# A change to a kernel

A Trainium2 kernel in Tile. Each change is traced through the code before it is run; then its result is given, and at the end why.

## The inputs

From the reference program:

~~~python
D_MODEL = 1024
BATCH = 1
SEQ = 512
DEPTH = 1
N_HEADS = 16
HEAD_DIM = 64
N_KV = 4
HPG = N_HEADS // N_KV
ATTN_DIM = N_HEADS * HEAD_DIM
KV_DIM = N_KV * HEAD_DIM
CMP_BLOCK = 32
CMP_STRIDE = 16
CMP_HIDDEN = 256
SEL_BLOCK = 64
N_SEL = 16
WINDOW = 512
Q_BLOCK = 128
FORCE_BONUS = 1e4
LRU_WIDTH = 1024
LRU_BLOCKS = 16
LRU_BW = LRU_WIDTH // LRU_BLOCKS
CONV_W = 4
LRU_C = 8.0
D_FF = -(-8 * D_MODEL // 768) * 256
IN_DIM = ATTN_DIM + 6 * KV_DIM + 3 * N_HEADS + 2 * LRU_WIDTH + 2 * D_MODEL
EPS = 1e-6
DEPTH_2 = 2
CHUNK = 64
QBLK = 128
POOL_WIDTH = D_MODEL
POOL_GROUPS = 4
POOL_GROUP = POOL_WIDTH // POOL_GROUPS
POOL_WINDOWS = (2, 4, 8, 16)
DIFF_QK_DIM = 128
DIFF_V_DIM = 2 * DIFF_QK_DIM
DIFF_HEADS = D_MODEL // DIFF_V_DIM
DIFF_QK_WIDTH = DIFF_HEADS * 2 * DIFF_QK_DIM
DIFF_V_WIDTH = DIFF_HEADS * DIFF_V_DIM
ROT_DIM = DIFF_QK_DIM // 4
ROPE_THETA = 500000.0
N_BRANCHES = 2
IN_WIDTH = POOL_WIDTH + 2 * DIFF_QK_WIDTH + DIFF_V_WIDTH + N_BRANCHES * D_MODEL
def setup_inputs(seed=0):
    out = dict(first_inputs(seed))
    for name, value in second_inputs(seed + 1).items():
        if name != "x":
            out[name + "_2"] = value
    return out
def setup_inputs(seed=0):
    import zlib
    import numpy as np
    out = dict(_drawn_inputs(seed))
    spreads = {}
    factors = {'norm1_g': 4.325,
     'q_norm_g': 8.0,
     'k_norm_g': 8.0,
     'cmp_pos_k': 8.0,
     'cmp_b1_k': 8.0,
     'cmp_b2_k': 21.795,
     'cmp_b1_v': 23.353,
     'cmp_b2_v': 8.0,
     'lru_ba': 8.0,
     'lru_bi': 8.0,
     'norm2_g': 3.099,
     'norm1_g_2': 2.991,
     'q_norm_g_2': 7.037,
     'k_norm_g_2': 6.734,
     'lam_k1_2': 3.096,
     'subln_g_2': 35.154,
     'pool_scale_2': 5.596,
     'norm2_g_2': 3.45}
    for name, (base, spread) in spreads.items():
        noise = np.random.default_rng([zlib.crc32(name.encode()), seed]).standard_normal(out[name].shape)
        drawn = base * np.exp(spread * noise) if base else spread * noise
        out[name] = __import__('jax').numpy.asarray(drawn.astype(out[name].dtype))
    for name, factor in factors.items():
        out[name] = (out[name] * factor).astype(out[name].dtype)
    return out
~~~

## The kernel

This version passes the check below. Parts that the changes do not touch are left out, as marked.

~~~python
import math
from contextlib import ExitStack
import numpy as np
import concourse.bass as bass
import concourse.tile as tile
from concourse import mybir
from concourse.masks import make_identity
from concourse._compat import with_exitstack
F32 = mybir.dt.float32
F32R = mybir.dt.float32r
I32 = mybir.dt.int32
AF = mybir.ActivationFunctionType
OP = mybir.AluOpType
PSUM = bass.MemoryType.PSUM
DRAM = bass.MemoryType.DRAM
P = 128
T = 512
NT = T // P
D = 1024
KC = D // P
FF = 2816
FC = FF // P
EPS = 1e-6
BIG = 1e30
GELU_C = math.sqrt(2.0 / math.pi)
SLOPES = [float(s) for s in np.power(2.0, -8.0 * np.arange(1, 17) / 16).astype(np.float32)]
COLS = {}
ROWS = {}
def _layout(table, items):
    o = 0
    for name, n in items:
        table[name] = (o, n)
        o += n
    return o
NCOL = _layout(COLS, [
    ("g1", 8), ("g2", 8), ("cw", 32), ("cb", 8), ("ba", 8), ("bi", 8), ("lam", 8),
    ("posk", 16), ("posv", 16),
    ("g1_0", 8), ("g1_1", 8), ("g2_0", 8), ("g2_1", 8), ("sub_0", 2), ("sub_1", 2), ("ps_0", 8), ("ps_1", 8),
])
NROW = _layout(ROWS, [
    ("qg", 64), ("kg", 192), ("b2k", 64), ("b2v", 64),
    ("qg_0", 128), ("qg_1", 128), ("kg_0", 128), ("kg_1", 128),
])
POOL_W = (2, 4, 8, 16)
class Piece:
    def __init__(self, ap, n=1024, name=""):
        self.ap = ap
        self.name = name
        self.n = n
        self.f = self.H = self.L = None
class Prog:
    def __init__(self):
        self.steps = []
    def add(self, fn, pieces=()):
        self.steps.append((list(pieces), fn))
class HL:
    __slots__ = ("H", "L")
    def __init__(self, H, L):
        self.H = H
        self.L = L
@with_exitstack
def two_blocks(ctx: ExitStack, tc: tile.TileContext, I, out, dbg=None, upto=None, on_step=None):
    nc = tc.nc
    PE, ACT, DVE, POOL, SP = nc.tensor, nc.scalar, nc.vector, nc.gpsimd, nc.sync
    const = ctx.enter_context(tc.tile_pool(name="const", bufs=1))
    slots = ctx.enter_context(tc.tile_pool(name="slots", bufs=1))
    wpool = ctx.enter_context(tc.tile_pool(name="wpool", bufs=1))
    tmp = ctx.enter_context(tc.tile_pool(name="tmp", bufs=1))
    psum = ctx.enter_context(tc.tile_pool(name="psum", bufs=1, space=PSUM))
    dram = ctx.enter_context(tc.tile_pool(name="dram", bufs=1, space=DRAM))
    NS = 70
    uid = [0]
    def nm(s):
        uid[0] += 1
        return f"{s}{uid[0]}"
    def slot(dt=F32, n=512):
        return slots.tile([P, n], dt, tag="s" if n == 512 else "s2", name=nm("s"), bufs=NS if n == 512 else 1)
    def tp(shape, dt=F32, tag="tmp", bufs=2):
        return tmp.tile(shape, dt, tag=tag, name=nm(tag), bufs=bufs)
    def bank(tag, bufs, shape=(P, 512), dt=F32):
        return psum.tile(list(shape), dt, tag=tag, name=nm(tag), bufs=bufs)
    def gbank(shape=(P, 512)):
        return bank("g", 3, shape)
    def sbank(shape=(P, 512)):
        return bank("s", 2, shape)
    def tbank(shape=(P, 512)):
        return bank("t", 2, shape)
    def obank(shape=(P, 512)):
        return bank("o", 1, shape)
    def f32(ap):
        return ap.bitcast(F32)
    def mm(o, l, r, start, stop):
        PE.matmul(o, l, r, start=start, stop=stop, skip_group_check=True)
    def tt(o, a, b, op, eng=None):
        (eng or DVE).tensor_tensor(o, a, b, op)
    def stt(o, a, s, b, op0, op1):
        DVE.scalar_tensor_tensor(o, a, s, b, op0=op0, op1=op1)
    def ts(o, a, s1, op0, s2=None, op1=None):
        if op1 is None:
            DVE.tensor_scalar(o, a, s1, None, op0=op0)
        else:
            DVE.tensor_scalar(o, a, s1, s2, op0=op0, op1=op1)
    def act(o, a, f, **kw):
        ACT.activation(o, a, f, **kw)
    def rsqrt(o, v, n):
        t = tp([P, n], tag="rq", bufs=2)
        DVE.tensor_scalar(t.bitcast(I32), v.bitcast(I32), 1, None, op0=OP.logical_shift_right)
        DVE.tensor_scalar(o.bitcast(I32), t.bitcast(I32), -1.0, float(0x5F3759DF), op0=OP.mult, op1=OP.add)
        for _ in range(3):
            tt(t, o, o, OP.mult)
            stt(t, t, -0.5, v, OP.mult, OP.mult)
            stt(o, t, 1.5, o, OP.add, OP.mult)
    def split(o, src, eng=None):
        act(o.H, src, AF.Copy)
        tt(o.L, src, f32(o.H), OP.subtract, eng)
    def dump(name, ap):
        if dbg is not None and name in dbg:
            SP.dma_start(dbg[name], ap)
    cols = const.tile([P, NCOL], F32, name="cols")
    SP.dma_start(cols, I["cols"])
    rows = const.tile([P, NROW], F32, name="rows")
    def col(name, i=0):
        o, _ = COLS[name]
        return cols[:, o + i:o + i + 1]
    def row(name, a=0, n=None):
        o, m = ROWS[name]
        return rows[:, o + a:o + a + (n or m)]
    ident = const.tile([P, P], F32, name="ident")
    make_identity(nc, ident)
    ones = const.tile([P, P], F32, name="ones")
    POOL.memset(ones, 1.0)
    def load(name, shape):
        t = const.tile(list(shape), F32, name=name)
        SP.dma_start(t, I[name])
        return t
    WF, WH = 3, 3
    stream = []
    state = {"dma": 0, "split": 0, "cur": 0}
    def w_dma(upto_i):
        while state["dma"] < min(upto_i, len(stream)):
            p = stream[state["dma"]]
            p.f = wpool.tile([P, 1024], F32, tag="wf", name=nm("wf"), bufs=WF)
            SP.dma_start(p.f[:, :p.n], p.ap)
            state["dma"] += 1
    def w_split(upto_i, pool_l=False):
        while state["split"] < min(upto_i, len(stream)):
            i = state["split"]
            w_dma(i + 1)
            p = stream[i]
            h = wpool.tile([P, 1024], F32R, tag="wh", name=nm("wh"), bufs=WH)
            act(h[:, :p.n], p.f[:, :p.n], AF.Copy)
            l = wpool.tile([P, 1024], F32R, tag="wl", name=nm("wl"), bufs=WH)
            tt(l[:, :p.n], p.f[:, :p.n], f32(h)[:, :p.n], OP.subtract, POOL if pool_l else DVE)
            p.H, p.L = h, l
            state["split"] += 1
    prog = Prog()
    mode = {"pool_l": False}
    def emit():
        stream.clear()
        for pieces, _ in prog.steps:
            stream.extend(pieces)
        for n, (pieces, fn) in enumerate(prog.steps):
            if on_step:
                on_step(n, pieces[0].name if pieces else fn.__qualname__.split(".")[-1] if "lambda" not in fn.__qualname__ else
                        "L" + str(fn.__code__.co_firstlineno))
            if pieces:
                w_split(state["cur"] + len(pieces), mode["pool_l"])
                state["cur"] += len(pieces)
            fn()
            if pieces:
                for p in pieces:
                    p.f = p.H = p.L = None
                w_dma(state["cur"] + WF - 1)
                w_split(state["cur"] + 2, mode["pool_l"])
    def fm_blocks(ps, piece, blocks, first, last):
        n = len(blocks)
        for i, (b, x) in enumerate(blocks):
            c = slice(b * P, (b + 1) * P)
            mm(ps, piece.H[:, c], x.H, first and i == 0, False)
            mm(ps, piece.H[:, c], x.L, False, False)
            mm(ps, piece.L[:, c], x.H, False, last and i == n - 1)
    def fm_unit(piece, xs, evac):
        def fn():
            ps = gbank()
            fm_blocks(ps, piece, list(enumerate(xs)), True, True)
            evac(ps)
        prog.add(fn, [piece])
    def fm_pair(pa, pb, xs, ea, eb, between=None):
        def fn():
            x = list(enumerate(xs))
            a, b = gbank(), gbank()
            fm_blocks(a, pa, x[:-1], True, False)
            fm_blocks(b, pb, x[:-1], True, False)
            fm_blocks(a, pa, x[-1:], False, True)
            fm_blocks(b, pb, x[-1:], False, True)
            if between:
                between()
            ea(a)
            eb(b)
        prog.add(fn, [pa, pb])
    def tm_unit(p0, p1, xs, part, last=None):
        W = {}
        def half(h):
            def fn():
                if h == 0:
                    W[0], W[1] = (p0.H, p0.L), (p1.H, p1.L)
                ps = gbank((P, 2, 256))
                for k in range(KC):
                    wH, wL = W[k // 4]
                    x = xs[k]
                    w = slice((k % 4) * 256, (k % 4 + 1) * 256)
                    for e in range(2):
                        t = 2 * h + e
                        c = slice(t * P, (t + 1) * P)
                        mm(ps[:, e, :], x.H[:, c], wH[:, w], k == 0 and e == 0, False)
                        mm(ps[:, e, :], x.H[:, c], wL[:, w], False, False)
                        mm(ps[:, e, :], x.L[:, c], wH[:, w], False, k == KC - 1 and e == 1)
                part(h, ps)
                if h == 1:
                    W.clear()
                    if last:
                        last()
            return fn
        return [lambda: prog.add(half(0), [p0, p1]), lambda: prog.add(half(1))]
    class Norm:
        pass
    def norm_begin():
        n = Norm()
        n.acc = None
        n.count = 0
        return n
    def scaled(x, gain):
        o = HL(slot(F32R), slot(F32R))
        act(o.H, x, AF.Copy, scale=gain)
        stt(o.L, x, gain, f32(o.H), OP.mult, OP.subtract)
        return o
    def norm_tile(n, k, x, gain):
        o = scaled(x, gain)
        if n.acc is None:
            n.acc = slot()
            tt(n.acc, x, x, OP.mult, POOL)
# ... lines 242 to 250 left out
    def tok_rstd(accs, width):
        ps = tbank()
        for t in range(NT):
            for i, a in enumerate(accs):
                mm(ps[:, t:t + 1], a[:, t * P:(t + 1) * P], ones[:, 0:1], i == 0, i == len(accs) - 1)
        v = tp([P, NT], tag="rv", bufs=2)
        ts(v, ps[:, :NT], 1.0 / width, OP.mult, EPS, OP.add)
        r = tp([P, NT], tag="rt", bufs=2)
        rsqrt(r, v, NT)
        return r
    def tok_bcast(r):
        ps = tbank()
        d = slot()
        for t in range(NT):
            c = slice(t * P, (t + 1) * P)
            ts(d[:, c], ident, r[:, t:t + 1], OP.mult)
            mm(ps[:, c], ones, d[:, c], True, True)
        o = slot()
        act(o, ps, AF.Copy)
        return o
    def norm_end(n):
        n.r = tok_rstd(n.acc if isinstance(n.acc, list) else [n.acc], D)
        n.bc = tok_bcast(n.r)
    def transpose(o, i):
        PE.transpose(o, i, ident)
    xs = [None] * KC
    X = [None] * KC
# ... lines 278 to 299 left out
    S = {}
    def consts_1():
        SP.dma_start(rows, I["rows"].to_broadcast([P, NROW]))
        S["kgq"] = const.tile([P, 3, 64], F32, name="kgq")
# ... lines 304 to 324 left out
        t = [const.tile([P, 8], F32, name=f"sp{i}") for i in range(7)]
# ... lines 326 to 339 left out
        S["A"] = const.tile([P, 8], F32, name="spA")
        ts(S["A"], t[6], -4.0, OP.mult)
        S["hA"] = const.tile([P, 8], F32, name="sphA")
        ts(S["hA"], t[6], -2.0, OP.mult)
        S["hba"] = const.tile([P, 16], F32, name="hba")
        ts(S["hba"], cols[:, COLS["ba"][0]:COLS["ba"][0] + 16], 0.5, OP.mult)
    def wsrc(name, i):
        return Piece(I[name][i], name=f"{name}{i}")
    KV = {"k": [None] * 4, "v": [None] * 4}
    def cmp_unit(c, j):
        def evac(ps):
            for g, lo in ((2 * j, 0), (2 * j + 1, 64)):
                a = slot()
                tt(a[lo:lo + 64, :], ps[lo:lo + 64, :], n1.bc[lo:lo + 64, :], OP.mult)
                if lo == 0:
                    act(a[64:128, 0:511], a[0:64, 1:512], AF.Copy)
                else:
                    act(a[0:64, 1:512], a[64:128, 0:511], AF.Copy)
                KV[c][g] = a
        return wsrc("wcmp", (0 if c == "k" else 2) + j), evac
    Z = {}
    def cmp_z(c):
        pos = cols[:, COLS["pos" + c][0]:COLS["pos" + c][0] + 16]
        zf = [slot() for _ in range(4)]
        for q in range(4):
            POOL.memset(zf[q].rearrange("p (l g n) -> p l g n", l=4, g=4)[:, :, :, 31:32], 0.0)
            for g in range(4):
# ... lines 367 to 371 left out
                tt(z, s, pos[:, 4 * q:4 * q + 4, None].to_broadcast([P, 4, 31]), OP.add, POOL)
        zz = []
        for q in range(4):
            o = HL(slot(F32R), slot(F32R))
            split(o, zf[q])
            zz.append(o)
        Z[c] = zz
        KV[c] = None
    def cmp_hidden(c):
        st = {}
        for q in range(4):
            pc = wsrc("w1" + c, q)
            def fn(q=q, pc=pc):
# ... lines 385 to 394 left out
                if q == 3:
                    x1 = tp([P, 256], tag="c1")
                    tt(x1, ps, S["b1"][:, 256 * "kv".index(c):256 * "kv".index(c) + 256], OP.add)
                    S["hid" + c] = gelu2(x1, 256, "cg")
                    Z[c] = None
            prog.add(fn, [pc])
    def gelu2(x, n, tag):
        u = tp([P, n], tag=tag + "u")
        act(u, x, AF.Square)
        stt(u, u, 1.0 / 0.044715, x, OP.add, OP.mult)
        act(u, u, AF.Tanh, scale=GELU_C * 0.044715)
        stt(u, u, 1.0, x, OP.add, OP.mult)
        return u
    def cmp_out_k():
        hid = S["hidk"]
        pt = tbank((P, 2, 2 * P))
        for c in range(2):
            transpose(pt[:, c, :P], hid[:, c * P:(c + 1) * P])
        ht = tp([P, 2, P], tag="ht")
        act(ht, pt[:, :, :P], AF.Copy, scale=0.5)
        ps = tbank()
        for c in range(2):
            mm(ps[:, :64], ht[:, c, :], S["w2k"][:, c, :], c == 0, c == 1)
        kc = tp([P, 64], tag="kc")
        tt(kc, ps[:, :64], row("b2k"), OP.add)
        sq = tp([P, 64], tag="kcs")
        tt(sq, kc, kc, OP.mult)
        v = tp([P, 1], tag="kcv")
        DVE.tensor_reduce(v, sq, axis=mybir.AxisListType.X, op=OP.add)
        ts(v, v, 1.0 / 64, OP.mult, EPS, OP.add)
        r = tp([P, 1], tag="kcr")
        rsqrt(r, v, 1)
        kd = tp([P, 2, 64], tag="kd")
        for d in range(2):
            stt(kd[:, d, :], kc, r, S["kgq"][:, 0, :], OP.mult, OP.mult)
        pt = tbank()
        transpose(pt[:, :P], kd.rearrange("p a b -> p (a b)"))
        S["kcT"] = HL(const.tile([P, P], F32R, name="kcH"), const.tile([P, P], F32R, name="kcL"))
        split(S["kcT"], pt[:, :P])
    def cmp_out_v():
# ... lines 435 to 449 left out
        S["vc"] = const.tile([P, 4, P], F32R, name="vc")
        act(S["vc"][:, :, 0:64], vf, AF.Copy)
        tt(S["vc"][:, :, 64:128], vf, f32(S["vc"])[:, :, 0:64], OP.subtract)
    def nsa_gates():
# ... lines 454 to 457 left out
        for t in range(NT):
            for k in range(KC):
                mm(ps[:, t, :48], X[k][:, t * P:(t + 1) * P], wg[:, k, :], k == 0, k == KC - 1)
        hr = tp([P, NT], tag="hr", bufs=1)
        ts(hr, n1.r, 0.5, OP.mult)
        S["gate"] = const.tile([P, NT, 48], F32, name="gate")
        for t in range(NT):
            act(S["gate"][:, t, :], ps[:, t, :48], AF.Tanh, scale=hr[:, t:t + 1])
        ts(S["gate"], S["gate"], 0.5, OP.mult, 0.5, OP.add)
        for k in range(KC):
            X[k] = None
    LR = [dict() for _ in range(KC)]
    lru = [None] * KC
    m1d = [dram.tile([P, 512], F32, name=f"m1d{k}") for k in range(KC)]
    t3d = [dram.tile([P, 512], F32, name=f"t3d{k}") for k in range(KC)]
    def lru_x(k):
        def evac(ps):
            xb = slot()
            tt(xb, ps, n1.bc, OP.mult)
            xc = slot()
            cw = COLS["cw"][0] + 4 * k
            ts(xc, xb, cols[:, cw + 3:cw + 4], OP.mult, col("cb", k), OP.add)
            for j in range(3):
                d = 3 - j
                stt(xc[:, d:], xb[:, :T - d], cols[:, cw + j:cw + j + 1], xc[:, d:], OP.mult, OP.add)
            LR[k]["xc"] = xc
        return wsrc("wlx", k), evac
    def lru_g(k):
        def evac(ps):
            x = slot()
            tt(x, ps, n1.bc, OP.mult)
            g = slot()
            act(g, x, AF.Square)
            stt(g, g, 1.0 / 0.044715, x, OP.add, OP.mult)
            act(g, g, AF.Tanh, scale=GELU_C * 0.044715)
            stt(g, g, 1.0, x, OP.add, OP.mult)
            LR[k]["g"] = g
        return wsrc("wlg", k), evac
    def lru_ri(k):
        L = LR[k]
        xc = L["xc"]
        pr, pi = sbank(), sbank()
        mm(pr, S["bd"][0, k // 4][:, k % 4, :], xc, True, True)
        mm(pi, S["bd"][1, k // 4][:, k % 4, :], xc, True, True)
        t1 = slot()
        act(t1, pr, AF.Tanh, scale=0.5, bias=S["hba"][:, k:k + 1])
        t2 = slot()
        act(t2, pi, AF.Tanh, scale=0.5, bias=S["hba"][:, 8 + k:9 + k])
        stt(xc, t2, 1.0, xc, OP.add, OP.mult)
        v0 = slot()
        act(v0, t1, AF.Exp, scale=S["A"][:, k:k + 1], bias=S["A"][:, k:k + 1])
        th = slot()
        act(th, t1, AF.Tanh, scale=S["hA"][:, k:k + 1], bias=S["hA"][:, k:k + 1])
        ts(v0, v0, 0.5, OP.mult, 0.5, OP.add)
        p = slot()
        stt(p, th, 1.0, v0, OP.subtract, OP.mult)
        stt(v0, p, 2.0, v0, OP.add, OP.mult)
        a = slot()
        stt(a, th, 1.0, v0, OP.add, OP.mult)
        tt(xc, xc, v0, OP.mult, POOL)
        L["th"], L["a"] = th, a
    def lru_sqrt(ks):
        for k in ks:
            act(LR[k]["th"], LR[k]["th"], AF.Sqrt, scale=-1.0)
    def lru_scan(k):
        L = LR[k]
        tt(L["xc"], L["xc"], L["th"], OP.mult, POOL)
        h = slot()
        DVE.tensor_tensor_scan(h, L["a"], L["xc"], 0.0, op0=OP.mult, op1=OP.add)
        stt(h, h, 0.5, L["g"], OP.mult, OP.mult)
        if k == 0:
            dump("lru0", h)
        lru[k] = HL(slot(F32R), slot(F32R))
        split(lru[k], h)
        LR[k] = None
    mg1 = [None] * KC
    def gate_t(store, name, k):
        def evac(ps):
            z = slot()
            tt(z, ps, n1.bc, OP.mult)
            store[k] = slot()
            act(store[k], z, AF.Tanh, scale=0.5)
        return wsrc(name, k), evac
    def mg1_unit(k):
        piece, ev = gate_t(mg1, "wmg1", k)
        def evac(ps):
            ev(ps)
            SP.dma_start(t3d[k], mg1[k])
        return piece, evac
    def o_lru(k):
        def evac(ps):
            m = slot()
            SP.dma_start(m, t3d[k])
            stt(m, m, 1.0, ps, OP.add, OP.mult)
            SP.dma_start(m1d[k], m)
        return wsrc("wol", k), evac
    QT, KT, VT = {}, {}, {}
    def heads_norm(zs, n, width, hs=None):
        sq = tp([P, NT * n, width], tag="hsq", bufs=1)
        act(sq, zs, AF.Square)
        ss = tp([P, NT * n], tag="hss")
        DVE.tensor_reduce(ss, sq, axis=mybir.AxisListType.X, op=OP.add)
        ts(ss, ss, 1.0 / width, OP.mult, EPS, OP.add)
        r = tp([P, NT * n], tag="hr_")
        rsqrt(r, ss, NT * n)
        return r
    def tok_evac(nrm, shape):
        zz = []
        def part(h, ps):
            if h == 0:
                zz.append(tp([P, NT, *shape], tag="zs", bufs=1))
            for e in range(2):
                t = 2 * h + e
                act(zz[0][:, t].rearrange("p a b -> p (a b)"), ps[:, e, :], AF.Copy, scale=nrm.r[:, t:t + 1])
        return part, zz
    def q_unit(g):
        part, zz = tok_evac(n1, (4, 64))
        def evac():
            zs = zz.pop()
            z3 = zs.rearrange("p t h d -> p (t h) d")
            r = heads_norm(z3, 4, 64)
            rr = r.rearrange("p (t h) -> p t h", t=NT)
            tt(rr, rr, S["hs"][:, None, 4 * g:4 * g + 4].to_broadcast([P, NT, 4]), OP.mult)
            tt(z3, z3, r[:, :, None].to_broadcast([P, 16, 64]), OP.mult)
            S["zq", g] = zs
        def tail():
            zs = S.pop(("zq", g))
            for hp in range(2):
                pt = tbank()
                for t in range(NT):
                    transpose(pt[:, t * P:(t + 1) * P], zs[:, t, 2 * hp:2 * hp + 2, :].rearrange("p a b -> p (a b)"))
                for e in range(2):
                    q = slot(F32R)
                    lo = 64 * e
                    act(q[0:64, :], pt[lo:lo + 64, :], AF.Copy)
                    tt(q[64:128, :], pt[lo:lo + 64, :], f32(q)[0:64, :], OP.subtract)
                    QT[4 * g + 2 * hp + e] = q
        return [wsrc("wq", 2 * g), wsrc("wq", 2 * g + 1)], part, evac, tail
    def kv_unit(g):
        part, zz = tok_evac(n1, (4, 64))
        def evac():
            zs = zz.pop()
            sq = tp([P, NT, 2, 64], tag="hsq", bufs=1)
            act(sq, zs[:, :, 0:2, :], AF.Square)
            ss = tp([P, NT * 2], tag="hss")
            DVE.tensor_reduce(ss, sq.rearrange("p t c d -> p (t c) d"), axis=mybir.AxisListType.X, op=OP.add)
            ts(ss, ss, 1.0 / 64, OP.mult, EPS, OP.add)
            r = tp([P, NT, 2], tag="hr_")
            rsqrt(r.rearrange("p t c -> p (t c)"), ss, NT * 2)
            kd = tp([P, NT, 2, 2, 64], tag="hsq", bufs=1)
            for c in range(2):
                tt(zs[:, :, c, :], zs[:, :, c, :], r[:, :, c:c + 1].to_broadcast([P, NT, 64]), OP.mult)
                for d in range(2):
                    tt(kd[:, :, c, d, :], zs[:, :, c, :],
                       S["kgq"][:, c + 1:c + 2, :].to_broadcast([P, NT, 64]), OP.mult)
            S["kd", g] = kd
            vs = []
            for c in range(2):
                v = slot(F32R)
                vv = v.rearrange("p (t e d) -> p t e d", t=NT, e=2)
                act(vv[:, :, 0, :], zs[:, :, 2 + c, :], AF.Copy)
                tt(vv[:, :, 1, :], zs[:, :, 2 + c, :], f32(vv)[:, :, 0, :], OP.subtract)
                vs.append(v)
            VT[g] = vs
        def tail():
            kd = S.pop(("kd", g))
            ks = []
            for c in range(2):
                pt = tbank()
                for t in range(NT):
                    transpose(pt[:, t * P:(t + 1) * P], kd[:, t, c].rearrange("p a b -> p (a b)"))
                o = HL(slot(F32R), slot(F32R))
                split(o, pt)
                ks.append(o)
            KT[g] = ks
        return [wsrc("wkv", 2 * g), wsrc("wkv", 2 * g + 1)], part, evac, tail
    PC = {}
    def cmp_scores(g):
        ps = sbank((P, NT, 4, 32))
        for i in range(NT):
            for hl in range(4):
                q = QT[4 * g + hl][:, i * P:(i + 1) * P]
                mm(ps[:, i, hl, :], q, S["kcT"].H[:, 32 * g:32 * g + 32], True, False)
                mm(ps[:, i, hl, :], q, S["kcT"].L[:, 32 * g:32 * g + 32], False, True)
        s = slot().rearrange("p (i h n) -> p i h n", i=NT, h=4)
        for hl in range(4):
            tt(s[:, :, hl, :], ps[:, :, hl, :], S["Dc"], OP.add)
        tt(s, s, S["sl"][:, None, 4 * g:4 * g + 4, None].to_broadcast([P, NT, 4, 32]), OP.mult)
        m = tp([P, NT, 4], tag="cm")
        DVE.tensor_reduce(m, s, axis=mybir.AxisListType.X, op=OP.max)
        ts(m, m, -1e25, OP.max)
        tt(s, s, m[:, :, :, None].to_broadcast([P, NT, 4, 32]), OP.subtract)
        act(s, s, AF.Exp)
        c = tp([P, NT, 4], tag="cs")
        DVE.tensor_reduce(c, s, axis=mybir.AxisListType.X, op=OP.add)
        ts(c, c, 1e-30, OP.max)
        DVE.reciprocal(c, c)
        gt = S["gate"].rearrange("p t (h b) -> p t h b", b=3)[:, :, 4 * g:4 * g + 4, 0]
        tt(c, c, gt, OP.mult)
        tt(s, s, c[:, :, :, None].to_broadcast([P, NT, 4, 32]), OP.mult)
        PC[g] = s
    def cmp_probs(g):
        s = PC[g]
        pt = tbank()
        for i in range(NT):
            transpose(pt[:, i * P:(i + 1) * P], s[:, i].rearrange("p a b -> p (a b)"))
        o = HL(slot(F32R), slot(F32R))
        split(o, pt)
        PC[g] = o
    PR, PTT = {}, {}
    def pcols(pr, i, a=0, b=None):
        t, o = ((pr[1], 0), (pr[2], 0), (pr[1], 128), (pr[0], 0))[i]
        return t[:, o + a:o + ((i + 1) * P if b is None else b)]
    def sc_group(h, br, tiles):
        g = h // 4
        key = (h, br)
        if key not in PR:
            PR[key] = ([slot(), slot(), slot()], tp([P, NT], tag="pm", bufs=3), tp([P, NT], tag="psm", bufs=3))
        pr, mx, sm = PR[key]
        ps = sbank()
        o = 0
        where = []
        for i in tiles:
# ... lines 681 to 684 left out
            mm(ps[:, o:o + n2], q, KT[g][br].L[:, :n2], False, True)
            where.append((i, n, o))
            o += n
        for i, n, o in where:
# ... lines 689 to 694 left out
    def sc_scale(h, br):
        pr, mx, sm = PR[h, br]
        c = tp([P, NT], tag="pc", bufs=2)
        DVE.reciprocal(c, sm)
        gt = S["gate"].rearrange("p t (h b) -> p t h b", b=3)[:, :, h, 1 + br]
        tt(c, c, gt, OP.mult)
        for i in range(NT):
            p = pcols(pr, i)
            if i >= 2:
                act(p, p, AF.Copy, scale=c[:, i:i + 1])
            else:
                ts(p, p, c[:, i:i + 1], OP.mult)
    def p_transpose(key, store, pr, grp):
        pt = tbank()
        js = ((0,), (1,), (2, 3))[grp]
        o = 0
        for j in js:
            for i in range(j, NT):
                transpose(pt[:, o:o + P], pcols(pr, i, j * P, (j + 1) * P))
                o += P
        t = HL(slot(F32R), slot(F32R))
        act(t.H[:, :o], pt[:, :o], AF.Copy)
        tt(t.L[:, :o], pt[:, :o], f32(t.H)[:, :o], OP.subtract)
        store.setdefault(key, []).append(t)
    def pt_cols(ts_, j):
        if j == 0:
            return ts_[0].H[:, :512], ts_[0].L[:, :512], 0
        if j == 1:
            return ts_[1].H[:, :384], ts_[1].L[:, :384], 128
        if j == 2:
            return ts_[2].H[:, :256], ts_[2].L[:, :256], 256
        return ts_[2].H[:, 256:384], ts_[2].L[:, 256:384], 384
    OB = {}
    attn = [None] * KC
    of = {}
# ... lines 730 to 758 left out
    def attn_split(k):
        attn[k] = HL(slot(F32R), slot(F32R))
        split(attn[k], of.pop(k))
    def chain(units):
        for u in units:
            fm_unit(u[0], xs, u[1])
    def tm_add(u):
        for f in tm_unit(u[0][0], u[0][1], xs, u[1], u[2]):
            f()
# ... lines 768 to 804 left out
    NSEQ = len(seq)
    fill = {}
    def at(n, f):
        fill.setdefault(n, []).append(f)
    for k in range(KC):
        u = o_lru(k)
        at(WOL[k], lambda u=u: fm_unit(u[0], lru, u[1]))
# ... lines 812 to 820 left out
        at(a, lambda u=u: fm_unit(u[0], xs, u[1]))
# ... lines 822 to 838 left out
        def second():
            if b:
                p_transpose(b, PTT, PR[b][0], 2)
                del PR[b]
            if a:
                sc_scale(*a)
# ... lines 845 to 855 left out
    def load_res():
        for k in range(KC):
            x1[k] = slot()
            SP.dma_start(x1[k], I["xT"][k])
        S["m1"] = [None] * KC
        for k in range(KC):
            S["m1"][k] = slot()
            SP.dma_start(S["m1"][k], m1d[k])
    def o_attn(k):
        def evac(ps):
            m = slot()
            stt(m, mg0[k], 1.0, ps, OP.add, OP.mult)
            tt(m, m, S["m1"][k], OP.add)
            merged[k] = HL(slot(F32R), slot(F32R))
            act(merged[k].H, m, AF.Copy, scale=0.5)
            stt(merged[k].L, m, 0.5, f32(merged[k].H), OP.mult, OP.subtract)
            mg0[k] = S["m1"][k] = None
        return wsrc("woa", k), evac
# ... lines 874 to 883 left out
    def residual(ps, k, norm, store, gname):
        tt(x1[k], ps, x1[k], OP.add)
        if norm is not None:
            store[k] = norm_tile(norm, k, x1[k], col(gname, k))
    def out_proj(name, src, norm, store, gname):
        def ev(k):
            return lambda ps: residual(ps, k, norm, store, gname)
        fm_pair(wsrc(name, 0), wsrc(name, 1), src, ev(0), ev(1))
        for k in range(2, KC):
            fm_unit(wsrc(name, k), src, ev(k))
# ... lines 894 to 896 left out
        def ev_gate(n):
            def evac(ps):
                z = slot()
                tt(z, ps, norm.bc, OP.mult)
                t = slot()
                act(t, z, AF.Tanh, scale=0.5)
                stt(t, t, 1.0, z, OP.add, OP.mult)
                tt(t, t, norm.bc, OP.mult, POOL)
                tg[n] = t
            return evac
        def ev_up(n):
            def evac(ps):
                f = slot()
                stt(f, ps, 0.5, tg.pop(n), OP.mult, OP.mult)
                hid[n] = HL(slot(F32R), slot(F32R))
                split(hid[n], f)
            return evac
# ... lines 914 to 937 left out
    def dump_x(name):
        def fn():
            if dbg is not None and name in dbg:
                for k in range(KC):
                    SP.dma_start(dbg[name][k], x1[k])
        prog.add(fn)
# ... lines 944 to 953 left out
    def consts_2():
# ... lines 955 to 959 left out
        for l in range(2):
# ... lines 961 to 963 left out
            tt(pr, lm[:, 0:2], lm[:, 2:4], OP.mult)
            e = tp([P, 2], tag="lme", bufs=1)
            DVE.tensor_reduce(e, pr, axis=mybir.AxisListType.X, op=OP.add)
            act(e, e, AF.Exp)
            S["lam", l] = const.tile([P, 1], F32, name=f"lamb{l}")
# ... lines 969 to 971 left out
            S["sub", l] = const.tile([P, 2], F32, name=f"sub{l}")
            o = COLS[f"sub_{l}"][0]
            ts(S["sub", l], cols[:, o:o + 2], 1.0 - li, OP.mult)
    def layer(l):
        nrm, X2 = nb[l], xb[l]
        mrg = [None] * KC
        A = [dict() for _ in range(4)]
        sc = 128.0 ** -0.5
        def qk_unit(h, which):
            w = ("wq2", "wk2")[which]
            part, zz = tok_evac(nrm, (2, P))
            def evac():
                zs = zz.pop()
                z3 = zs.rearrange("p t h d -> p (t h) d")
                r = heads_norm(z3, 2, 128)
                tt(z3, z3, r[:, :, None].to_broadcast([P, 8, P]), OP.mult)
                tt(z3, z3, row(("qg_%d", "kg_%d")[which] % l)[:, None, :].to_broadcast([P, 8, P]), OP.mult)
                cs = S["cos"][:, :, None, :].to_broadcast([P, NT, 2, 32])
                sn = S["sin"][:, :, None, :].to_broadcast([P, NT, 2, 32])
                z = zs[:, :, :, 0:32]
                m = slot().rearrange("p (t c d) -> p t c d", t=NT, c=2)
                tt(m[:, :, :, 32:48], z[:, :, :, 16:32], sn[:, :, :, 0:16], OP.mult)
                tt(m[:, :, :, 48:64], z[:, :, :, 0:16], sn[:, :, :, 16:32], OP.mult)
                tt(m[:, :, :, 0:32], z, cs, OP.mult)
                tt(z, m[:, :, :, 0:32], m[:, :, :, 32:64], OP.add)
                A[h]["z", which] = zs
            def tail():
                zs = A[h].pop(("z", which))
                o = []
                for c in range(2):
                    pt = tbank()
                    for t in range(NT):
                        transpose(pt[:, t * P:(t + 1) * P], zs[:, t, c, :])
                    x = HL(slot(F32R), slot(F32R))
                    split(x, pt)
                    o.append(x)
                A[h][which] = o
            return [wsrc(f"{w}_{l}", 2 * h), wsrc(f"{w}_{l}", 2 * h + 1)], part, evac, tail
        def v_unit(h):
            def part(b, ps):
                v = HL(slot(F32R), slot(F32R))
                A[h].setdefault("v", []).append(v)
                for e in range(2):
                    t = 2 * b + e
                    c = slice(e * 256, e * 256 + 256)
                    act(v.H[:, c], ps[:, e, :], AF.Copy, scale=nrm.r[:, t:t + 1])
                    stt(v.L[:, c], ps[:, e, :], nrm.r[:, t:t + 1], f32(v.H)[:, c], OP.mult, OP.subtract)
            return [wsrc(f"wv2_{l}", 2 * h), wsrc(f"wv2_{l}", 2 * h + 1)], part, None
        def u_unit(k):
            gi, w = k // 2, POOL_W[k // 2]
            def evac(ps):
# ... lines 1023 to 1036 left out
                split(o, f)
                A[gi]["pool"].append(o)
            return wsrc(f"wu2_{l}", k), evac
        def g_unit(k, which):
            def evac(ps):
                z = slot()
                tt(z, ps, nrm.bc, OP.mult)
                t = slot()
                act(t, z, AF.Tanh, scale=0.5)
                A[k // 2]["g", which, k % 2] = t
            return wsrc(("wga2_%d", "wgb2_%d")[which] % l, k), evac
        def pool_unit(gi):
            piece = Piece(I[f"wp2_{l}"][gi], 512, f"wp2_{l}{gi}")
            def fn():
                xs_ = A[gi].pop("pool")
                for n in range(2):
                    ps = gbank()
                    for k in range(2):
                        c = slice(k * 256 + n * P, k * 256 + (n + 1) * P)
                        mm(ps, piece.H[:, c], xs_[k].H, k == 0, False)
                        mm(ps, piece.H[:, c], xs_[k].L, False, False)
                        mm(ps, piece.L[:, c], xs_[k].H, False, k == 1)
                    t = A[gi]["g", 0, n]
                    ts(t, t, 1.0, OP.add)
                    stt(t, ps, col(f"ps_{l}", 2 * gi + n), t, OP.mult, OP.mult)
            prog.add(fn, [piece])
        def scores(h, c, tiles):
            st = A[h]
            if ("P", c) not in st:
                st["P", c] = ([slot(), slot(), slot()], tp([P, NT], tag="pm", bufs=3), tp([P, NT], tag="psm", bufs=3))
            pr, mx, smm = st["P", c]
            ps = sbank()
            q, k = st[0][c], st[1][c]
            o = 0
            where = []
            for i in tiles:
                n = (i + 1) * P
                n2 = max(n, 256)
                t = slice(i * P, (i + 1) * P)
                mm(ps[:, o:o + n2], q.H[:, t], k.H[:, :n2], True, False)
                mm(ps[:, o:o + n2], q.H[:, t], k.L[:, :n2], False, False)
                mm(ps[:, o:o + n2], q.L[:, t], k.H[:, :n2], False, True)
                where.append((i, n, o))
                o += n
            for i, n, o in where:
                p = pcols(pr, i)
                DVE.tensor_tensor_reduce(p, ps[:, o:o + n], S["M2"][:, 384 - 128 * i:512], -sc, 3.0e38,
                                         OP.add, OP.min, mx[:, i:i + 1])
            for i, n, o in where:
                p = pcols(pr, i)
                act(p, p, AF.Exp, scale=-1.0, bias=mx[:, i:i + 1], accum_out=smm[:, i:i + 1])
        def combine(h):
            st = A[h]
            p0, _, s0 = st["P", 0]
            p1, _, s1 = st["P", 1]
            c = tp([P, 2, NT], tag="c2")
            DVE.reciprocal(c[:, 0], s0)
            DVE.reciprocal(c[:, 1], s1)
            ts(c[:, 1], c[:, 1], S["lam", l], OP.mult)
            for i in range(NT):
                a = pcols(p0, i)
                b = pcols(p1, i)
                ts(b, b, c[:, 1, i:i + 1], OP.mult)
                stt(a, a, c[:, 0, i:i + 1], b, OP.mult, OP.subtract)
        def transposes(h, grp):
            p_transpose("pt", A[h], A[h]["P", 0][0], grp)
        def pv2(h, f):
            st = A[h]
            o = obank()
            for j in range(NT):
                v = st["v"][j // 2]
                c = slice((j % 2) * 256 + f * P, (j % 2) * 256 + (f + 1) * P)
                H, L, q0 = pt_cols(st["pt"], j)
                mm(o[:, q0:], v.H[:, c], H, j == 0, False)
                mm(o[:, q0:], v.H[:, c], L, False, False)
                mm(o[:, q0:], v.L[:, c], H, False, j == NT - 1)
            x = slot()
            act(x, o, AF.Copy)
            sq = slot()
            act(sq, o, AF.Square)
            st["o", f] = (x, sq)
            if f == 1:
                for kk in ("pt", "v", 0, 1, ("P", 0), ("P", 1)):
                    st.pop(kk)
        def sub_r(h):
            st = A[h]
            acc = st["o", 0][1]
            tt(acc, acc, st["o", 1][1], OP.add)
            st["r"] = tok_rstd([acc], 256)
        def sub_b(h):
            st = A[h]
            bc = tok_bcast(st["r"])
            for f in range(2):
                x, _ = st.pop(("o", f))
                stt(x, x, S["sub", l][:, f:f + 1], bc, OP.mult, OP.mult)
                t = st.pop(("g", 1, f))
                stt(x, t, 1.0, x, OP.add, OP.mult)
                p = st.pop(("g", 0, f))
                tt(x, x, p, OP.add)
                k = 2 * h + f
                mrg[k] = HL(slot(F32R), slot(F32R))
                act(mrg[k].H, x, AF.Copy, scale=0.5)
                stt(mrg[k].L, x, 0.5, f32(mrg[k].H), OP.mult, OP.subtract)
        qk = [[qk_unit(h, w) for w in range(2)] for h in range(4)]
        vv = [v_unit(h) for h in range(4)]
        def fm(u):
            return [lambda: fm_unit(u[0], X2, u[1])]
        def addf(f):
            return [lambda: prog.add(f)]
        def tm(u, tail=None):
            return tm_unit(u[0][0], u[0][1], X2, u[1], u[2])
        a, b = u_unit(0), u_unit(1)
        fm_pair(a[0], b[0], X2, a[1], b[1], between=lambda: norm_end(nrm))
        def qkv(h):
            return (tm(qk[h][0]) + tm(qk[h][1]) + tm(vv[h]) + addf(qk[h][0][3]) + addf(qk[h][1][3]))
        def uab(h, u=True):
            r = []
            if u:
                r += fm(u_unit(2 * h)) + fm(u_unit(2 * h + 1))
            r += fm(g_unit(2 * h, 0)) + fm(g_unit(2 * h + 1, 0))
            r += [lambda: pool_unit(h)]
            r += fm(g_unit(2 * h, 1)) + fm(g_unit(2 * h + 1, 1))
            return r
        def attn_steps(h):
            return [
                lambda: (scores(h, 0, (3,)), scores(h, 0, (0, 2))),
                lambda: (scores(h, 0, (1,)), scores(h, 1, (3,))),
                lambda: (scores(h, 1, (0, 2)), scores(h, 1, (1,))),
                lambda: combine(h),
                lambda: (transposes(h, 0), transposes(h, 1)),
                lambda: transposes(h, 2),
                lambda: pv2(h, 0),
                lambda: pv2(h, 1),
                lambda: sub_r(h),
                lambda: sub_b(h),
            ]
        def weave(units, steps):
            n = max(1, len(units))
            done = 0
            for i, u in enumerate(units):
                u()
                want = (i + 1) * len(steps) // n
                while done < want:
                    prog.add(steps[done])
                    done += 1
            for s in steps[done:]:
                prog.add(s)
        weave(qkv(0), [])
        weave(uab(0, False) + qkv(1), attn_steps(0))
        weave(uab(1) + qkv(2), attn_steps(1))
        weave(qkv(3) + uab(2), attn_steps(2))
        weave(uab(3), attn_steps(3))
        out_proj(f"wo2_{l}", mrg, nb2[l], xfb[l], f"g2_{l}")
        dump_x(f"xc{l}")
        ffn((f"wg2_{l}", f"wu2f_{l}", f"wd2_{l}"), xfb[l], nb2[l],
            nb[1] if l == 0 else None, xb[1] if l == 0 else None, "g1_1")
        dump_x(f"xd{l}")
    layer(0)
    layer(1)
    def store():
        for k in range(KC):
            SP.dma_start(out[k], x1[k])
    prog.add(store)
    if upto:
        prog.steps = prog.steps[:upto]
    emit()
def _fm(w):
    k, n = w.shape
    return w.reshape(k // P, P, n // P, P).transpose(2, 1, 0, 3).reshape(n // P, P, k)
def _tm(w):
    n = w.shape[1]
    return w.reshape(2, 4, P, n // 256, 256).transpose(3, 0, 2, 1, 4).reshape(n // 128, P, 1024)
def _down(w):
    b = w.reshape(FC, P, KC, P).transpose(2, 0, 1, 3).reshape(FC, 8, P, P)
    return b.transpose(0, 2, 1, 3).reshape(FC, P, 1024)
def _cols(v):
    return v.reshape(-1, P).T
def _consts():
    p = np.arange(P)[:, None]
    u = np.arange(512)[None, :] - 384
    dt = np.where(p - u >= 0, -(p - u).astype(np.float32), np.float32(-BIG)).astype(np.float32)
    t = (np.arange(NT)[None, :, None] * P + np.arange(P)[:, None, None])
    n = np.arange(32)[None, None, :]
    dc = t - (16 * n + 31)
    dc = np.where((dc >= 0) & (n < 31), -dc.astype(np.float32), np.float32(-BIG)).astype(np.float32)
    m2 = np.zeros((P, 512), np.float32)
    m2[:64, 448:] = -BIG
    pos = np.arange(T, dtype=np.float32)
    inv_freq = (500000.0 ** (-np.arange(0, 32, 2, dtype=np.float64) / 32)).astype(np.float32)
    ang = (pos[:, None] * inv_freq[None, :]).astype(np.float32).astype(np.float64)
    cos = np.cos(ang).astype(np.float32).reshape(NT, P, 16).transpose(1, 0, 2)
    sin = np.sin(ang).astype(np.float32).reshape(NT, P, 16).transpose(1, 0, 2)
    cos, sin = np.concatenate([cos, cos], axis=2), np.concatenate([-sin, sin], axis=2)
    inv = np.stack([1.0 / np.minimum(np.arange(16) + 1.0, w) for w in POOL_W]).astype(np.float32)
    sl = np.array(SLOPES, np.float64)
    return {
        "Dtab": dt, "Dctab": dc, "M2tab": m2, "cos": cos, "sin": sin,
        "inv": np.broadcast_to(inv[None], (P, 4, 16)),
        "hstab": np.broadcast_to((0.125 / sl).astype(np.float32)[None], (P, 16)),
        "sltab": np.broadcast_to(sl.astype(np.float32)[None], (P, 16)),
    }
def _prepare(inputs):
    a = {k: np.asarray(v) for k, v in inputs.items()}
    o = dict(_consts())
    o["xT"] = a["x"][0].T.reshape(KC, P, T)
    w = a["w_in"][0]
    q, kv, gs, lx, lg, m0, m1 = np.split(w, np.cumsum([1024, 1536, 48, 1024, 1024, 1024]), axis=1)
    kv = kv.reshape(D, 6, 4, 64)
    o["wq"] = _tm(q)
    o["wkv"] = _tm(kv[:, [2, 4, 3, 5]].transpose(0, 2, 1, 3).reshape(D, 1024))
    o["wcmp"] = _fm(kv[:, [0, 1]].reshape(D, 512))
    o["wgs"] = gs.reshape(KC, P, 48).transpose(1, 0, 2)
    o["wlx"], o["wlg"], o["wmg0"], o["wmg1"] = _fm(lx), _fm(lg), _fm(m0), _fm(m1)
    o["woa"], o["wol"], o["wo"] = _fm(a["w_o_attn"][0]), _fm(a["w_o_lru"][0]), _fm(a["w_out"][0])
    o["wg"], o["wu"], o["wd"] = _fm(a["w_gate"][0]), _fm(a["w_up"][0]), _down(a["w_down"][0])
    for c in "kv":
        o["w1" + c] = (a["cmp_w1_" + c][0].reshape(4, 4, P, 256).transpose(0, 2, 1, 3).reshape(4, P, 1024))
        o["w2" + c] = a["cmp_w2_" + c][0].reshape(2, P, 64).transpose(1, 0, 2)
    for n in ("wa", "wi"):
        o[n] = a["lru_" + n][0].reshape(KC, 2, 64, 64).transpose(1, 2, 0, 3)
    cols = {
        "g1": _cols(a["norm1_g"][0]), "g2": _cols(a["norm2_g"][0]),
        "cw": a["conv_w"][0][:, 0].reshape(4, KC, P).transpose(2, 1, 0).reshape(P, 32),
        "cb": _cols(a["conv_b"][0]), "ba": _cols(a["lru_ba"][0]), "bi": _cols(a["lru_bi"][0]),
        "lam": _cols(a["lru_lambda"][0]),
        "posk": a["cmp_pos_k"][0].reshape(16, P).T, "posv": a["cmp_pos_v"][0].reshape(16, P).T,
    }
    rows = {
        "qg": a["q_norm_g"][0], "kg": a["k_norm_g"][0].reshape(-1),
        "b2k": a["cmp_b2_k"][0], "b2v": a["cmp_b2_v"][0],
    }
    o["b1"] = np.concatenate([a["cmp_b1_k"][0], a["cmp_b1_v"][0]])[None]
    lam4 = np.stack([a["lam_q1_2"], a["lam_q2_2"], a["lam_k1_2"], a["lam_k2_2"]], axis=1)
    o["lam4"] = lam4[:, None]
    for l in range(2):
        u, q, k, v, ga, gb = np.split(a["w_in_2"][l], 6, axis=1)
        o[f"wu2_{l}"], o[f"wga2_{l}"], o[f"wgb2_{l}"] = _fm(u), _fm(ga), _fm(gb)
        o[f"wq2_{l}"], o[f"wk2_{l}"], o[f"wv2_{l}"] = _tm(q), _tm(k), _tm(v)
        o[f"wp2_{l}"] = a["pool_w_2"][l].reshape(4, 2, P, 256).transpose(0, 2, 1, 3).reshape(4, P, 512)
        o[f"wo2_{l}"] = _fm(a["w_out_2"][l])
        g, up = np.split(a["w_ffn_in_2"][l], 2, axis=1)
        o[f"wg2_{l}"], o[f"wu2f_{l}"], o[f"wd2_{l}"] = _fm(g), _fm(up), _down(a["w_ffn_out_2"][l])
        cols[f"g1_{l}"], cols[f"g2_{l}"] = _cols(a["norm1_g_2"][l]), _cols(a["norm2_g_2"][l])
        cols[f"sub_{l}"], cols[f"ps_{l}"] = _cols(a["subln_g_2"][l]), _cols(a["pool_scale_2"][l])
        rows[f"qg_{l}"], rows[f"kg_{l}"] = a["q_norm_g_2"][l], a["k_norm_g_2"][l]
    o["cols"] = np.concatenate([cols[n] for n in COLS], axis=1)
    o["rows"] = np.concatenate([rows[n] for n in ROWS])[None]
    return {k: np.ascontiguousarray(v) for k, v in o.items()}
def kernel(**inputs):
    import concourse.bacc as _bacc
    from concourse.bass_utils import run_bass_kernel_spmd as _run
    arrays = _prepare(inputs)
    nc = _bacc.Bacc("TRN2", target_bir_lowering=False, num_devices=1)
    aps = {k: nc.dram_tensor("in_" + k, v.shape, mybir.dt.from_np(v.dtype), kind="ExternalInput").ap()
           for k, v in arrays.items()}
    out = nc.dram_tensor("out_0_dram", (KC, P, T), F32, kind="ExternalOutput").ap()
# ... lines 1293 to 1298 left out
~~~

## The check

Each version is built for the chip and then run in the instruction-level simulator with its race detector on. The run must end, and the outputs must be finite and agree with the reference within bounds. A version can fail by a data race, a semaphore race, a deadlock, NaN or inf, wrong values, a read of memory that it has not written, or a refusal by the build. The simulator fills memory that was never written with NaN and refuses most reads of bytes that still belong to an earlier tile. Tile gives a tile its slot at its first write; tiles of one tag take their slots in the order in which the code first writes them, while other ready work may be reordered; a deadlock over slots is found when the kernel is built. The race detector takes semaphore waits and drains, with what follows from them, as order. Queue order serves between TensorE's matmuls and transposes, except in the row-tile case below; on another engine it does not order a compute instruction's write after an earlier compute instruction's read, whatever the distance. It also counts as data races, when nothing orders them, two engines on one PSUM bank and 32-partition quadrant, reads included; two matmuls from different row tiles of one tiling mode into one bank and quadrant; and two Pool instructions in which different Q7 cores both read or both write the same 16 partitions, the cores being counted from each operand's start partition. A wait on an engine's compute instruction covers its earlier compute instructions. Most reads of SBUF or PSUM bytes last written under another tensor's name are refused, padding included.

## Change 1, to the kernel above

~~~diff
--- before.py
+++ after.py
@@ -1159,9 +1159,12 @@
             return r
         def attn_steps(h):
             return [
-                lambda: (scores(h, 0, (3,)), scores(h, 0, (0, 2))),
-                lambda: (scores(h, 0, (1,)), scores(h, 1, (3,))),
-                lambda: (scores(h, 1, (0, 2)), scores(h, 1, (1,))),
+                lambda: scores(h, 0, (3,)),
+                lambda: scores(h, 0, (0, 2)),
+                lambda: scores(h, 0, (1,)),
+                lambda: scores(h, 1, (3,)),
+                lambda: scores(h, 1, (0, 2)),
+                lambda: scores(h, 1, (1,)),
                 lambda: combine(h),
                 lambda: (transposes(h, 0), transposes(h, 1)),
                 lambda: transposes(h, 2),
@@ -1181,8 +1184,8 @@
                     done += 1
             for s in steps[done:]:
                 prog.add(s)
-        weave(qkv(0), [])
-        weave(uab(0, False) + qkv(1), attn_steps(0))
+        weave(tm(qk[0][0]) + tm(qk[0][1]) + tm(vv[0]) + addf(qk[0][0][3]) + fm(g_unit(0, 0)) + addf(qk[0][1][3]), [])
+        weave(uab(0, False)[1:] + qkv(1), attn_steps(0))
         weave(uab(1) + qkv(2), attn_steps(1))
         weave(qkv(3) + uab(2), attn_steps(2))
         weave(uab(3), attn_steps(3))
~~~

### Trace

1. The diff, hunk by hunk.
- Hunk 1: the first three entries of `attn_steps`, each holding two `scores` calls, become six entries of one call each. The list grows from 10 to 13 steps. It touches PSUM tag "s" (2 bufs), slot tag "s" (NS=70), tags "pm"/"psm" (3 bufs), and the placement computed in `weave`.
- Hunk 2: `fm(g_unit(0, 0))` moves out of `uab(0, False)` (`[1:]`) to a place between the q tail and the k tail of head 0. It touches PSUM tags "g" and "t", tags "zs"/"hsq", the weight stream (wf/wh/wl), and the key `A[0]["g",0,0]`.

2. Hunk 2, list contents. `uab(0, False)` = [g(0,0), g(1,0), pool(0), g(0,1), g(1,1)]. `[1:]` drops exactly g(0,0), which is now added once, earlier. `pool_unit(0)` reads `A[0]["g",0,0]` and `["g",0,1]`. Both are set before it. g(0,0) reads `nrm.bc`, which `norm_end` writes in the `between` of the earlier `fm_pair`. The evac takes two `slot()` tiles and no "zs" tile. The weight stream is built from `prog.steps` in order, so the piece simply moves.

3. Are the "zs" slots (bufs=1) affected? `tok_evac` takes `tp(..., tag="zs", bufs=1)` at h == 0. In `qkv(h)` the q tile must stay live until the q tail, while the k unit's half 0 allocates another tile before that tail. With a single slot the k half's ACT copy waits for the release of the q tile, and the release needs the q-tail transposes on TensorE. In program order those come after the k matmuls and the v matmuls. This looks like a cycle in the passing code, so it has to be resolved here.
- Slots are given at first write and other ready work may be reordered. The q-tail transposes depend only on q's zs and a "t" bank, so Tile can schedule them early.
- That holds only if the "t" tiles, which are first written in code order, have no earlier "t" tile depending on the k evac.
- Likewise the q-tail's `slot()` tiles (`split(x, pt)`) belong to tag "s" and are first written in code order. Earlier "s" tiles include the rope scratch `m = slot()` of the k evac, which reads k's zs. That would close a cycle: k zs needs the q release, the q release needs both transposes groups.

4. Testing that cycle. The release of q's zs depends on its accessors, which are the 8 transposes only. They write two `tbank()` tiles (c=0, c=1) and "t" has 2 bufs. So the transposes can finish without `split` running, provided both "t" slots are free and every earlier "t" tile has been written and released. In the passing code this is how the single zs slot works. The condition for every head: no "t" tile allocated in code between k half 0 and the q tail may depend on k's zs. A "t" tile's release needs its evacuation into "s" slots, which are ordered after `m` of the k evac once they come after k half 1 in code.

5. Head 0. Code order: q0,q1,k0,k1,v0,v1,qtail,g(0,0),ktail. No "t" tile lies between k0 and qtail. g(0,0) sits after qtail. Its "g" bank follows the banks of k0, k1, v0 and v1, which drain once the k zs is granted. No new edge points back to the q transposes.

6. Weave 2, old placement. Units: 5 + 8 = 13, steps 10, `want=(i+1)*10//13` gives 0,1,2,3,3,4,5,6,6,7,8,9,10. Units 5..12 are q0,q1,k0,k1,v0,v1,qt,kt. After k0 (i=7) want=6, so step 5 (`transposes(h,2)`) is added after k0. After v0 comes pv2(0), after v1 pv2(1), after qt sub_r. So in the old code one "t" tile lies between k0 and qt. Its evacuation slots come before k1's `m`, so it drains independently. Its `act(t.H...)` can be scheduled while the k copy waits.

7. Weave 2, new placement. Units: 4 + 8 = 12, steps 13, `want=(i+1)*13//12` = 1,2,...,11,13. Units: 0 g(1,0), 1 pool, 2 g(0,1), 3 g(1,1), 4 q0, 5 q1, 6 k0, 7 k1, 8 v0, 9 v1, 10 qt, 11 kt. Step i follows unit i. Steps: 0-5 scores, 6 combine, 7 transposes(0),(1), 8 transposes(2), 9 pv2(0), 10 pv2(1), 11 sub_r, 12 sub_b.
- Step 7 follows k1, whose `last()` runs the k evac with `m = slot()`.
- Step 8 follows v0.
So three `tbank()` tiles (T0, T1, T2) now lie between k1 and qt.

8. Following the chain for head 1.
- qt's transposes need "t" tiles T3 and T4, first written after T0, T1 and T2.
- With 2 bufs, T2 needs T0 or T1 released, T3 needs a further release, and T4 needs all three released.
- Releasing T0 needs `act(t.H[:, :o], pt[:, :o], AF.Copy)`, the first write of `slot(F32R)`, tag "s".
- That tag is written in code order, so it comes after `m` in the k evac: `tt(m[..., 32:48], z[...], sn...)`.
- `z` is a view of k's zs, which is written by `act(zz[0][:, t]...)` in k0 and needs the only "zs" slot.
- That slot is held by q's zs until qt's transposes read it.
The cycle is: k zs → q zs release → qt transposes → T3/T4 → T0 release → "s" slot after `m` → k zs. Both zs tiles use the same tag string "zs" in the `tmp` pool with bufs=1, and `A[h]["z", which] = zs` stores the tile itself, with no copy.

9. Does the passing code avoid this in its other weaves? Old weave 3: units 7 + 8 = 15, `want=(i+1)*10//15`. k0 is i=9 (want 6) and q1 is i=8 (want 6), so the transposes come before k0. Between k1 (i=10, want 7) and v1 (i=12, want 8) lie only pv2 steps. sub_r follows qt. That weave is clean. Old weave 4, `qkv(3)+uab(2)`: qt is i=6, and after i=5 want is 4, so only scores and combine precede qt. That is clean too. The passing code never places a "t" tile between k1 and qt, which agrees with the analysis of step 4.

10. The remaining weaves in the new code. Weave 3 uses `want=(i+1)*13//15`. At i=9 (k0) want is 8, which adds step 7 after k0. At i=10 (k1) want is 9, which adds step 8, `transposes(h,2)`, after k1. T4 of qt needs that tile's predecessors released. T0 and T1 drain freely, T2 is held behind `m`, and T3 and T4 can pass one after the other only if T3 is released, which needs `split` slots behind `m`. That is a second cycle. Weave 4 has want 5 at i=5, only scores, so it is clean. Weave 5 has 7 units and no zs.

11. Other faults. The data order of the scores, combine and sub_b steps is kept. In weave 2 `sub_b(0)` comes last, after all of its g units. No new operands or shapes appear, and Tile generates the semaphores.

12. Weighing. The slot cycle of step 8 follows from printed lines and from the rule that tiles of one tag are first written in code order. It holds on every schedule, first in layer 0 for head 1, and it should be found when the kernel is built. The forecast is a deadlock.

Verdict before the run: it deadlocks (chance of passing: 10 in 100).

### Result

The version deadlocked.

~~~text
DeadlockException: Deadlock detected!
Tile zs1956_10206 (needed by I-10207, InstActivation from kernel.py::104) is waiting for a slot of tag 'zs' of pool 'tmp' (bufs=1); all of that tag's slots are held by zs1940_10049.
Tile wh1983_10389 (needed by I-10390, InstActivation from kernel.py::104) is waiting for a slot of tag 'wh' of pool 'wpool' (bufs=3); all of that tag's slots are held by wh1959_10213, wh1961_10217, wh1981_10385.
Tile wf2049_10707 (needed by I-10708, InstDMACopy from kernel.py::143) is waiting for a slot of tag 'wf' of pool 'wpool' (bufs=3); all of that tag's slots are held by wf1980_10383, wf2027_10614, wf2037_10661.
Tile t1985_10393 (needed by I-10394, InstMatmult from kernel.py::275) is waiting for a slot of tag 't' of pool 'psum' (bufs=2); all of that tag's slots are held by t1970_10309, t1973_10318.
Tile g1988_10401 (needed by I-10402, InstMatmult from kernel.py::93) is waiting for a slot of tag 'g' of pool 'psum' (bufs=3); all of that tag's slots are held by g1955_10157, g1964_10233, g1976_10326.
If the tiles on a line above must be live at the same time, raise bufs= for their tag or give some of them another tag.
  line 1296, in kernel: with tile.TileContext(nc) as tc:
~~~

## Trying a fix

Step 8 found it: zs1956 is k's tile, zs1940 q's; t1970 and t1973 are T0 and T1, and t1985 is T2. The repair must read q's tile before k's first write. Placing q's tail there also closes step 10's hazard, whatever `weave` inserts.

~~~diff
--- before.py
+++ after.py
@@ -1149,5 +1149,5 @@
         fm_pair(a[0], b[0], X2, a[1], b[1], between=lambda: norm_end(nrm))
         def qkv(h):
-            return (tm(qk[h][0]) + tm(qk[h][1]) + tm(vv[h]) + addf(qk[h][0][3]) + addf(qk[h][1][3]))
+            return (tm(qk[h][0]) + addf(qk[h][0][3]) + tm(qk[h][1]) + tm(vv[h]) + addf(qk[h][1][3]))
         def uab(h, u=True):
             r = []
@@ -1185,5 +1185,5 @@
             for s in steps[done:]:
                 prog.add(s)
-        weave(tm(qk[0][0]) + tm(qk[0][1]) + tm(vv[0]) + addf(qk[0][0][3]) + fm(g_unit(0, 0)) + addf(qk[0][1][3]), [])
+        weave(tm(qk[0][0]) + addf(qk[0][0][3]) + tm(qk[0][1]) + tm(vv[0]) + fm(g_unit(0, 0)) + addf(qk[0][1][3]), [])
         weave(uab(0, False)[1:] + qkv(1), attn_steps(0))
         weave(uab(1) + qkv(2), attn_steps(1))
~~~

Every q tail now precedes the k unit in code, so the single "zs" slot is released by earlier instructions only. List lengths and step counts stay, and six separate score steps remain. The four q result slots live longer; the printed lifetimes count to roughly 63 of 70 "s" slots in weave 5, which the patch does not raise. A weight-slot cycle is the remaining risk, but tail steps take no pieces. A pass is likely. Chance of passing: 88 in 100.

The patched version passed the check.

The run confirms that the patched order builds and gives right values; it was not run on a chip. The patch cures the fault and keeps six score steps. It gives up the k and v matmuls between q's evac and its transposes, and `g_unit(0, 0)` no longer directly follows q's tail. "Every q tail" is true in `layer` only: the first block's schedule is left out. "roughly 63" rests partly on left-out lines. Weave 3 was not tested alone. "The repair must read q's tile before k's first write" is too strong: the cycle would also be broken by a second "zs" slot, if it fits, or by keeping the `p_transpose` steps out of the stretch between k's `m = slot()` and q's tail. The latter was not run.

## Why change 1 failed

The deciding rule is in the check's description: tiles of one tag are first written in code order. The message prints the "zs" and "t" waits; the link through tag "s" is inferred from the code.

The kernel before the change also had `bufs=1`, but in `layer` no "t" tile stood between k's `m = slot()` and q's tail.

On a chip. The build stops while the instructions are being ordered, so no program exists and nothing reaches a chip.

The trace in hindsight. Steps 7 and 8 decided it, by the right cause. The `want` values of steps 6, 7, 9 and 10 recount correctly.

Step 4 is false in "the 8 transposes only". The four copies in `part`, the Square and the `tt` lines of q's evac also access zs, though they finish before the tail. Its sentence that a "t" tile's release needs "s" slots is too general: the bank in `tok_rstd` is read into an "rv" tile. It holds for the `p_transpose` banks that matter here.

Step 8's "T4 needs all three released" is too strict: with two slots T4 needs any three of T0 to T3 released. The cycle stands, because each of those releases needs "s" slots that follow `m`.

Step 9's "never places" holds for `layer`; the first block's schedule is left out. Step 12's "first in layer 0" is likely, since the message names no layer.

The failing run confirms the "zs" and "t" waits and detection at build. The patched version's pass agrees with the cause, but the "s" link and step 10's cycle remain inferred.

To carry over. When a change alters the step or unit counts of an interleaving such as `weave`, recompute where each step lands. Look for each tile whose slot a later tile of its tag must take although its last reader comes after that later tile in the code; with `bufs=1` that is the next tile of the tag. Check that this reader can still get the slots it needs. It cannot when earlier tiles of the tags it needs hold those slots and their release depends, directly or through same-tag write order, on the tile that waits for the reader.
